# A change to a kernel

A Trainium2 kernel in raw Bass. Each change is traced through the code before it is run; then its result is given, and at the end why.

## The inputs

From the reference program:

~~~python
D_MODEL = 1024
BATCH = 1
SEQ = 256
DEPTH = 2
GRID_W = 64
CTX_LEN = 256
HEAD_DIM = 64
D_CONV = 512
CONV_K = 31
NA_HEADS = 8
NA_MAX_ROWS = 8
NA_COLS = 16
WA_HEADS = 8
WA_KV_HEADS = 2
WA_WINDOW = 128
WA_BLOCK = 128
ROPE_BASE = 10000.0
EPS = 1e-6
D_NA = NA_HEADS * HEAD_DIM
D_WA = WA_HEADS * HEAD_DIM
D_WA_KV = WA_KV_HEADS * HEAD_DIM
SPLIT_SIZES = (2 * D_CONV, D_CONV, D_NA, D_NA, D_NA, D_NA, D_WA, D_WA_KV, D_WA_KV, D_WA, 3 * D_MODEL)
D_IN = sum(SPLIT_SIZES)
SPLIT_POINTS = tuple(int(v) for v in np.cumsum(SPLIT_SIZES)[:-1])
SPLIT_STARTS = (0,) + SPLIT_POINTS
NSA_HEADS = 8
NSA_GROUPS = 2
CMP_BLOCK = 32
CMP_STRIDE = 16
CMP_HIDDEN = 256
SEL_BLOCK = 64
SEL_TOPK = 8
NSA_WINDOW = 512
SWA_HEADS = 8
SWA_GROUPS = 2
SWA_WINDOW = 128
FOX_HEADS = 8
FOX_GATE_BIAS = 3.0
Q_BLOCK = 128
REL_BUCKETS = 32
REL_MAX_DIST = 128
D_FF = 2816
N_BRANCH = 3
LN_EPS = 1e-5
DN_ALPHA = (2 * DEPTH) ** 0.25
DN_BETA = (8 * DEPTH) ** -0.25
W_A = NSA_HEADS * HEAD_DIM
def setup_inputs(seed=0):
    out = dict(first_inputs(seed))
    for name, value in second_inputs(seed + 1).items():
        if name != "x":
            out[name + "_2"] = value
    return out
def setup_inputs(seed=0):
    import zlib
    import numpy as np
    out = dict(_drawn_inputs(seed))
    spreads = {}
    factors = {'ctx': 3.548,
     'norm_g': 8.0,
     'b_ada': 5.718,
     'conv_b': 8.0,
     'cln_g': 8.0,
     'cln_b': 8.0,
     'na_q_norm': 8.0,
     'na_k_norm': 8.0,
     'na_rpb': 8.0,
     'wa_q_norm': 8.0,
     'wa_k_norm': 8.0,
     'wa_sink': 8.0,
     'cmp_pe_k_2': 8.0,
     'cmp_pe_v_2': 7.578,
     'cmp_k_w1_2': 3.358,
     'cmp_k_w2_2': 3.446,
     'swa_sinks_2': 8.0,
     'fox_b_f_2': 64.0,
     'b_gate_2': 64.0}
    for name, (base, spread) in spreads.items():
        noise = np.random.default_rng([zlib.crc32(name.encode()), seed]).standard_normal(out[name].shape)
        drawn = base * np.exp(spread * noise) if base else spread * noise
        out[name] = jnp.asarray(drawn.astype(out[name].dtype))
    for name, factor in factors.items():
        out[name] = (out[name] * factor).astype(out[name].dtype)
    return out
~~~

## The kernel

This version passes the check below. Parts that the changes do not touch are left out, as marked.

~~~python
from contextlib import ExitStack
import numpy as np
import concourse.bass as bass
from concourse import mybir
F32 = mybir.dt.float32
F32R = mybir.dt.float32r
ALU = mybir.AluOpType
ACT = mybir.ActivationFunctionType
AX = mybir.AxisListType
P = 128
D = 1024
KT = D // P
S = 256
# ... lines 14 to 22 left out
CB = 16
# ... lines 24 to 38 left out
ADA_CHUNKS = 12
ADA_FIRST = 8
# ... lines 41 to 54 left out
    at, out = 0, {}
# ... lines 56 to 67 left out
VECS, N_VEC = _columns([
# ... lines 69 to 76 left out
        self.sem, self.n = sem, 0
def build(nc, wstream, xT, ctxT, cT, consts, vecs, rpb, rel, out):
    ctx = ExitStack()
    with ctx:
        names = {}
        def sb(name, shape, dt=F32, stack=ctx, side="left"):
            names[name] = names.get(name, 0) + 1
            if names[name] > 1:
                name = f"{name}_{names[name]}"
            return stack.enter_context(nc.sbuf_tensor(name, shape, dt, side=side))
        def count(name):
            return Count(ctx.enter_context(nc.semaphore(name)))
        ring = sb("ring", [P, RING, CB * P])
        w_hi = sb("w_hi", [P, 2, CB * P], F32R)
# ... lines 91 to 98 stand in the diff
        vec = sb("vec", [P, DEPTH, N_VEC])
        psum = ctx.enter_context(nc.psum_tensor("psum", [P, 4096], F32))
        def const(name, rows=P):
            a, b = CONSTS[name]
            return cst[0:rows, a:b]
        def par(layer, name):
            a, b = VECS[name]
            return vec[:, layer, a:b]
        landed = [count("landed_even"), count("landed_odd")]
        hi_done = count("hi_done")
        split_done = count("split_done")
        chunk_done = count("chunk_done")
        acc_free = count("acc_free")
        loaded = count("loaded")
        step = count("step")
# ... lines 114 to 119 stand in the diff
        tile_done = count("tile_done")
        updated = count("updated")
        centred = count("centred")
        squared = count("squared")
        rooted = count("rooted")
        scaled_x = count("scaled_x")
        affine = count("affine")
        upper = count("upper")
        lower = count("lower")
# ... lines 129 to 144 left out
        g0 = [0]
# ... lines 146 to 152 left out
        def round_next(act, i, s):
            c = g0[0] + s + 1
            act.wait_ge(landed[c % 2].sem, 16 * (c // 2 + i + 1))
            if c > 1 or not isinstance(i, int) or i:
                act.wait_ge(chunk_done.sem, c - 1 + 2 * i)
            for half in range(2):
                round_half(act, c, i, half)
        def round_half(act, c, i, half):
            h = slice(half * HALF, (half + 1) * HALF)
            act.activation(w_hi[:, c % 2, h], ring[:, (c + 2 * i) % RING, h], ACT.Copy).then_inc(hi_done.sem, 1)
# ... lines 163 to 166 left out
        def rest_half(dve, c, i, half):
            h = slice(half * HALF, (half + 1) * HALF)
            dve.wait_ge(hi_done.sem, 2 * c + 1 + half + 4 * i)
            dve.tensor_tensor(w_lo[:, c % 2, h], ring[:, (c + 2 * i) % RING, h],
                              w_hi[:, c % 2, h].bitcast(F32), ALU.subtract).then_inc(split_done.sem, 1)
# ... lines 172 to 189 left out
        def acc(s, n, at=0):
            a = 2048 * ((g0[0] + s) % 2) + at
            return psum[:, a:a + n]
        def pe_half(pe, i, s, half):
            pe.wait_ge(split_done.sem, 2 * (g0[0] + s) + 1 + half + 4 * i)
        def pe_acc(pe, i, s):
            c = g0[0] + s
            if c > 1 or not isinstance(i, int) or i:
                pe.wait_ge(acc_free.sem, c - 1 + 2 * i)
        def three(pe, o, w_cols, c, hi, lo, first, last):
            pe.matmul(o, w_hi[:, c, w_cols], hi, start=first, stop=False)
            pe.matmul(o, w_hi[:, c, w_cols], lo, start=False, stop=False)
            return pe.matmul(o, w_lo[:, c, w_cols], hi, start=False, stop=last)
        def pe_columns(pe, i, s, hi, lo, tok, kt=KT, before=None, out=None, half_read=None):
            if out is None:
                pe_acc(pe, i, s)
                out = acc(s, CB // kt * tok)
            c = (g0[0] + s) % 2
            for m in range(CB // kt):
                for k in range(kt):
                    n = m * kt + k
                    if n % (CB // 2) == 0:
                        pe_half(pe, i, s, 2 * n // CB)
                    if before and m == 0:
                        before(k)
                    mm = three(pe, out[:, m * tok:m * tok + tok], slice(n * P, n * P + P), c, hi(k), lo(k), k == 0,
# ... lines 216 to 221 stand in the diff
            pe_half(pe, 0, 0, 1)
            for k in range(KT):
                before(k)
                for m in range(2):
                    mm = three(pe, acc(0, tok, m * 512), slice((m * KT + k) * P, (m * KT + k + 1) * P), g0[0] % 2,
                               hi(k), lo(k), k == 0, k == KT - 1)
            mm.then_inc(chunk_done.sem, 1)
        def pe_rows(pe, i, s, tok, cols):
            pe_acc(pe, i, s)
            c = (g0[0] + s) % 2
            for t in range(tok // P):
                for k in range(KT):
                    if t == 0 and k % (KT // 2) == 0:
                        pe_half(pe, i, s, 2 * k // KT)
                    o = acc(s, cols, t * 256)
                    w = slice(k * 256, k * 256 + cols)
                    hi, lo = x_hi[:, k, t * P:t * P + P], x_lo[:, k, t * P:t * P + P]
                    pe.matmul(o, hi, w_hi[:, c, w], start=k == 0, stop=False)
                    pe.matmul(o, lo, w_hi[:, c, w], start=False, stop=False)
                    mm = pe.matmul(o, hi, w_lo[:, c, w], start=False, stop=k == KT - 1)
            mm.then_inc(chunk_done.sem, 1)
        def pe_stacked(pe, i, s, o, both, first, last):
# ... lines 244 to 250 left out
            mm.then_inc(chunk_done.sem, 1)
# ... lines 252 to 255 left out
        def start_stage(c_in):
            with nc.Block() as block:
# ... lines 258 to 264 left out
                def _(act):
                    act.dma_start(c_in[:], cT).then_inc(loaded.sem, 16)
                    act.wait_ge(landed[0].sem, 16)
                    for half in range(2):
                        h = slice(half * HALF, (half + 1) * HALF)
                        act.activation(w_hi[:, 0, h], ring[:, 0, h], ACT.Copy).then_inc(hi_done.sem, 1)
                    act.wait_ge(loaded.sem, 16)
                    act.activation(c_in[:], c_in[:], ACT.Silu).then_inc(step.sem, 1)
# ... lines 273 to 290 left out
        def modulation(dve, o, b_ada, at, turned_to, m0):
# ... lines 292 to 296 left out
            dve.wait_ge(modulated.sem, m0 + 1)
            dve.tensor_tensor(o, v[:, :, 2:4], o, ALU.add).then_inc(modulated.sem, 1)
# ... lines 299 to 303 left out
        def mod_stage(mod, rows, tables):
            r0, lb, t0, m0 = rooted.n, loaded.n, rows_turned.n, modulated.n
            with nc.Block() as block:
                @block.sync
                def _(sp):
                    sp.wait_ge(read.sem, read.n + 2)
# ... lines 310 to 312 left out
                def _(pe):
                    turn_rows(pe, rows, 2 * KT, 0)
                    pe.matmul(psum[0:2 * HEADS, 2048:2048 + 511], tables[0][:], tables[1][:], start=True, stop=True
                              ).then_inc(read.sem, 1)
                @block.scalar
                def _(act):
                    inverse_root(act, psum[:, 1024:1024 + 2 * S], rs[:], eps_col, r0)
                    act.wait_ge(read.sem, read.n + 1)
                    act.activation(tables[2][:], psum[0:2 * HEADS, 2048:2048 + 511], ACT.Copy).then_inc(read.sem, 1)
# ... lines 322 to 334 left out
        def ada_stage(rows, scratch, tables):
# ... lines 336 to 339 left out
            with nc.Block() as block:
# ... lines 341 to 373 left out
                def _(act):
                    act.preload_act_table_set("natural_log")
                    for j in range(n):
                        i, s = j // 2, j % 2
                        round_next(act, i, s)
                        act.wait_ge(chunk_done.sem, g0[0] + s + 1 + 2 * i)
# ... lines 380 to 396 left out
        def inverse_root(act, mean_square, rs, eps, done):
            act.activation(rs, mean_square, ACT.Ln, bias=eps).then_inc(rooted.sem, 1)
            act.wait_ge(rooted.sem, done + 1)
# ... lines 400 to 403 left out
        def model_norm(mod, scales, scratch):
            m0, u0, l0, s0 = mixed.n, upper.n, lower.n, scaled_x.n
            def act_steps(act):
                for k in range(KT):
# ... lines 408 to 411 left out
                    o.then_inc(mixed.sem, 1)
                round_next(act, 0, 0)
            def pool_steps(pool):
                for k in range(KT):
                    pool.wait_ge(mixed.sem, m0 + k + 1)
                    pool.tensor_copy(x_hi[:, k, :], scratch(k)).then_inc(upper.sem, 1)
            def dve_steps(dve):
                for n in range(KT + 3):
# ... lines 420 to 422 left out
                    if k >= 0:
                        dve.wait_ge(upper.sem, u0 + k + 1)
                        dve.tensor_tensor(x_lo[:, k, :], scratch(k), x_hi[:, k, :].bitcast(F32), ALU.subtract
                                          ).then_inc(lower.sem, 1)
# ... lines 427 to 429 left out
            n = Norm(None, act_steps, dve_steps, lambda pe, k: pe.wait_ge(lower.sem, l0 + k + 1))
            n.pool = pool_steps
            return n
        class Moments:
# ... lines 434 to 452 left out
            def act(self, act, c):
                act.preload_act_table_set("natural_log")
                if self.more:
                    act.wait_ge(landed[c % 2].sem, 16 * (c // 2 + 1))
                    act.wait_ge(chunk_done.sem, c - 1)
# ... lines 458 to 471 left out
        def layer_norm(layer, which):
            gains, biases = par(layer, f"ln{which}_g"), par(layer, f"ln{which}_b")
            r0, s0, u0, l0 = rooted.n, scaled_x.n, upper.n, lower.n
# ... lines 475 to 477 left out
            def act_steps(act):
# ... lines 479 to 482 left out
                for k in range(KT):
                    act.wait_ge(lower.sem, l0 + k + 1)
                    act.activation(src(k), src(k), ACT.Identity, bias=biases[:, k:k + 1]).then_inc(affine.sem, 1)
            def dve_steps(dve):
                dve.wait_ge(rooted.sem, r0)
                for n in range(KT + 2):
# ... lines 489 to 492 left out
                    if 0 <= k < KT:
                        dve.wait_ge(upper.sem, u0 + k + 1)
                        dve.scalar_tensor_tensor(out=x_lo[:, k, 0:S], in0=src(k), scalar=biases[:, k:k + 1],
                                                 in1=x_hi[:, k, 0:S].bitcast(F32), op0=ALU.add, op1=ALU.subtract
                                                 ).then_inc(lower.sem, 1)
# ... lines 498 to 500 left out
            return Norm(None, act_steps, dve_steps, lambda pe, k: pe.wait_ge(lower.sem, l0 + k + 1))
# ... lines 502 to 514 left out
        class Attention:
# ... lines 516 to 589 left out
            def dve(self, dve, t):
# ... lines 591 to 625 left out
                if 0 <= v < self.U:
                    n, gate = self.steps[v]["n"], self.steps[v].get("gate")
# ... lines 628 to 634 left out
                if v in self.ends and self.halves:
                    pair = self.steps[v]["pair"]
                    hi, lo = self.dst(pair)
# ... lines 638 to 645 left out
            def act_turned(self, act, t):
                v = t - self.LAG_T
                if 0 <= v < self.U:
# ... lines 649 to 654 left out
                    act.activation(self.probT[0:w, v % self.TURNS, :, 0:n],
                                   psum[0:w, at:at + wide].rearrange("p (h k) -> p h k", h=2)[:, :, 0:n],
                                   ACT.Copy).then_inc(turned_sb.sem, 1)
            def act_exp(self, act, t):
# ... lines 659 to 672 left out
                if self.halves and v in self.ends:
                    pair = self.steps[v]["pair"]
                    hi, _lo = self.dst(pair)
                    act.wait_ge(summed.sem, self.at(summed, v))
                    act.activation(hi, self.out(pair)[:, 0:hi.shape[1]], ACT.Copy).then_inc(taken_hi.sem, 1)
        def attention_buffers(st, keys, turned_at=None, side="left"):
# ... lines 679 to 681 left out
        def merge_stage(layer, branches, y, sg, prod, op_hi, op_lo, tok, take_out, halves):
# ... lines 683 to 691 left out
            if later:
                first, gates = 2, ADA_CHUNKS - ADA_FIRST
# ... lines 694 to 705 left out
            u0, l0, m0, a0, w0 = upper.n, lower.n, mixed.n, added.n, gpart.n
# ... lines 707 to 754 left out
            with nc.Block() as block:
# ... lines 756 to 892 left out
                def _(dve):
# ... lines 894 to 898 left out
                    for j, (kind, b, i) in enumerate(seq):
# ... lines 900 to 918 left out
                        if kind == "gate":
# ... lines 920 to 923 left out
                            dve.tensor_tensor(branches[b][:, m, 0:tok], branches[b][:, m, 0:tok], prod[:, m, 0:tok],
                                              ALU.mult).then_inc(mixed.sem, 1)
                        if (kind, i) == ("merge", 0):
                            for h in range(2):
                                m = slice(2 * h, 2 * h + 2)
                                dve.wait_ge(upper.sem, u0 + per_branch * b + h + 1)
                                dve.tensor_tensor(op_lo[:, m, 0:tok], branches[b][:, m, 0:tok],
                                                  op_hi[:, m, 0:tok].bitcast(F32), ALU.subtract
                                                  ).then_inc(lower.sem, 1)
                        if kind == "proj":
# ... lines 934 to 936 left out
                            dve.wait_ge(chunk_done.sem, g0[0] + j + 1)
                            if b:
                                dve.wait_ge(mixed.sem, m0 + 2 * b + 2)
# ... lines 940 to 948 left out
                            for piece in range(2 if b else 0):
# ... lines 950 to 955 left out
                                dve.tensor_tensor(dest, dest, prod[:, m, 0:tok], ALU.add).then_inc(added.sem, 1)
# ... lines 957 to 1008 left out
        def block1(layer):
            tok = 2 * S if layer == 0 else S
            sets = tok // S
            with ExitStack() as st:
# ... lines 1013 to 1040 left out
                with ExitStack() as st2:
# ... lines 1042 to 1047 left out
                    def take_out(dve, j, i, out):
                        dve.wait_ge(chunk_done.sem, g0[0] + j + 1)
# ... lines 1050 to 1062 left out
        def glu_stage(layer, cpad, glu_gate, tok, norm, na_bias):
# ... lines 1064 to 1068 left out
            with nc.Block() as block:
# ... lines 1070 to 1080 left out
                def _(pe):
                    hi, lo = model_operand(tok)
# ... lines 1083 to 1099 left out
                def _(act):
                    norm.act(act)
                    for j in range(n):
                        if j:
                            round_next(act, j // 2, j % 2)
                        act.wait_ge(chunk_done.sem, g0[0] + j + 1)
# ... lines 1106 to 1122 left out
                def _(dve):
                    norm.dve(dve)
                    for j in range(n):
                        if j:
                            rest_next(dve, j // 2, j % 2)
                        if j >= 2:
                            m = slice(2 * j - 4, 2 * j - 2)
                            dve.wait_ge(acc_free.sem, g0[0] + j + 1)
                            for w in range(sets):
                                v = cpad[:, m, w, PAD:PAD + S]
                                dve.tensor_tensor(v, v, glu_gate[:, m, w * S:w * S + S], ALU.mult
                                                  ).then_inc(read.sem, 1)
# ... lines 1135 to 1174 left out
        def qkv_stage(layer, tok, conv, nq, nk, nv, wq, wk, wv, tmp, st):
# ... lines 1176 to 1195 left out
            with nc.Block() as block:
# ... lines 1197 to 1228 left out
                def _(act):
                    for j, (gain, t, o) in enumerate(plan):
                        round_next(act, j // 2, j % 2)
                        act.wait_ge(chunk_done.sem, g0[0] + j + 1)
                        if gain is None:
                            a = acc(j % 2, 1024).rearrange("p (t c) -> p t c", t=4)[:, :, 0:o.shape[2]]
                            act.activation(o, a, ACT.Copy).then_inc(acc_free.sem, 1)
                        else:
                            a = acc(j % 2, 2 * t).rearrange("p (m t) -> p m t", m=2)
                            act.wait_ge(read.sem, d0 + 4)
# ... lines 1239 to 1250 left out
                def _(dve):
                    first = VECS["na_q"][0]
                    for a in (0, 2):
                        dve.tensor_scalar(gains[:, a:a + 1], vec[:, layer, first + a:first + a + 1], DH ** -0.5,
                                          None, ALU.mult).then_inc(read.sem, 1)
                        dve.tensor_copy(gains[:, a + 1:a + 2], vec[:, layer, first + a + 1:first + a + 2]
                                        ).then_inc(read.sem, 1)
# ... lines 1258 to 1269 left out
                def _(pool):
                    def norm(e):
# ... lines 1272 to 1280 left out
                    def finish(e):
# ... lines 1282 to 1285 left out
                        pool.tensor_tensor(q, q, sines[:], ALU.add).then_inc(finished.sem, 1)
# ... lines 1287 to 1309 left out
        def steps_of(tok, q, k, group, vals, bias, sink, pair0):
            steps = []
            for pair in range(4):
                for tile in range(tok // P):
                    h = (2 * pair, 2 * pair + 1)
                    first = 0 if tile < 2 else S
# ... lines 1316 to 1324 left out
        def attend_both(layer, tok, conv, nq, nk, nv, na_bias, wq, wk, wv):
            with ExitStack() as st:
# ... lines 1327 to 1332 left out
                a = Attention(near + window, lambda pair: (nq, wq)[pair // 4][:, pair % 4, 0:tok],
                              attention_buffers(st, 2 * S))
                with nc.Block() as block:
# ... lines 1336 to 1340 left out
                    def _(dve):
                        cuts = [len(conv.order) - conv.LATER + round(conv.LATER * t / a.U) for t in range(a.U + 1)]
# ... lines 1343 to 1346 left out
                    @block.scalar
                    def _(act):
                        for t in range(a.length):
                            a.act_turned(act, t)
                            a.act_exp(act, t)
        for layer in range(DEPTH):
            block1(layer)
        rel_bias = sb("rel_bias", [P, 2 * HEADS, 256])
        cmp_bias = sb("cmp_bias", [P, HEADS, 2, NC_CMP])
        class RelBias:
            BANKS = (1, 2, 3, 5, 6, 7)
            def __init__(self):
                self.lb, self.f0, self.m0, self.b = loaded.n, parted.n, mixed.n, step.n
                loaded.n += 32
                parted.n += 2
                mixed.n += HEADS
                step.n += 1
            def bank(self, k):
                at = 512 * self.BANKS[k % 6]
                return psum[:, at:at + 512]
            def sync(self, sp):
                for h in (0, HEADS):
                    sp.dma_start(rel_bias[:, h:h + HEADS, :], bass.AP(
                        table.tensor, h * 511, [[1, P], [511, HEADS], [1, 256]])).then_inc(loaded.sem, 16)
            def pe(self, pe, part):
                pe.wait_ge(loaded.sem, self.lb + 32)
                for k in (range(6), range(6, 8))[part]:
                    if part:
                        pe.wait_ge(mixed.sem, self.m0 + k - 5)
                    mm = pe.matmul(self.bank(k), const("flip"), rel_bias[:, 2 * k:2 * k + 2, :], start=True, stop=True)
                mm.then_inc(parted.sem, 1)
            def dve(self, dve, part):
                dve.wait_ge(parted.sem, self.f0 + part + 1)
                for k in (range(6), range(6, 8))[part]:
                    dve.tensor_tensor(rel_bias[:, 2 * k:2 * k + 2, :], self.bank(k).rearrange("p (h k) -> p h k", h=2),
                                      const("causal" if k < 4 else "causal_band").unsqueeze(1).to_broadcast(
                                          [P, 2, 256]), ALU.add).then_inc(mixed.sem, 1)
                if part:
                    dve.wait_ge(mixed.sem, self.m0 + 4)
                    m = const("cmp_mask").rearrange("p (t c) -> p t c", t=2).unsqueeze(1).to_broadcast(
                        [P, HEADS, 2, NC_CMP])
                    dve.tensor_tensor(cmp_bias[:, :, 1, :], rel_bias[:, 0:HEADS, 31:256:16], m[:, :, 1, :], ALU.add)
                    dve.tensor_tensor(cmp_bias[:, :, 0, 0:7], rel_bias[:, 0:HEADS, 159:256:16], m[:, :, 0, 0:7],
                                      ALU.add)
                    dve.tensor_copy(cmp_bias[:, :, 0, 7:], m[:, :, 0, 7:]).then_inc(step.sem, 1)
        def ffn_stage(layer, norm, more=True, bias=None):
            lead = 2 if bias else 1
            at = S if bias else 0
            up, down = FFN_UP_CHUNKS, FFN_DOWN_CHUNKS
            order = [(m + (5 if (g0[0] + up - 1) % 2 else 1)) % KT for m in range(KT)]
            moments = Moments(order, 512 * order[0] + S, more)
            d0, v0 = tile_done.n, updated.n
# ... lines 1399 to 1404 stand in the diff
                gate = sb("gate", [P, 2, S], stack=st)
                hid = sb("hid", [P, 2, S], stack=st)
                def first(i, s):
                    return isinstance(i, int) and (i, s) == (0, 0)
                def pairs_of(eng, chunk, between=None):
                    for i in range(lead):
                        chunk(i, 0)
                        chunk(i, 1)
                        if between:
                            between(eng, i)
                    with eng.Fori(lead, up // 2) as i:
                        chunk(i, 0)
                        chunk(i, 1)
                with nc.Block() as block:
                    @block.sync
                    def _(sp):
                        if bias:
                            bias.sync(sp)
# ... lines 1423 to 1434 stand in the diff
                            pe_half(pe, up // 2 + i, s, 1)
                            pe.wait_ge(lower.sem, l0 + 2 * s + 2 + 4 * i)
                            for m in order:
                                o = psum[:, 512 * m:512 * m + S]
                                for k in range(2):
                                    kt = 4 * i + 2 * s + k
                                    b = (k * KT + m) * P
                                    mm = three(pe, o, slice(b, b + P), c, h_hi[:, kt, :], h_lo[:, kt, :], False, k == 1)
                                mm.then_inc((chunk_done if m == order[-1] else tile_done).sem, 1)
                        def chunk(i, s, start):
                            c = (g0[0] + s) % 2
                            for k in range(2):
                                pe_half(pe, up // 2 + i, s, k)
                                kt = 4 * i + 2 * s + k
                                pe.wait_ge(lower.sem, l0 + 2 * s + k + 1 + 4 * i)
                                for m in order:
                                    if start and k == 0 and m == order[-2]:
                                        pe.wait_ge(acc_free.sem, g0[0] + up)
                                    b = (k * KT + m) * P
                                    o = psum[:, 512 * m:512 * m + S]
                                    pe.matmul(o, w_hi[:, c, b:b + P], h_hi[:, kt, :], start=start and k == 0,
                                              stop=False)
                                    pe.matmul(o, w_hi[:, c, b:b + P], h_lo[:, kt, :], start=False, stop=False)
                                    mm = pe.matmul(o, w_lo[:, c, b:b + P], h_hi[:, kt, :], start=False, stop=False)
                            mm.then_inc(chunk_done.sem, 1)
                        pe.wait_ge(acc_free.sem, g0[0] + up - 1)
# ... lines 1461 to 1465 left out
                        last_chunk(down // 2, 0)
                        moments.pe(pe, tile_ready)
                    @block.scalar
                    def _(act):
                        if norm:
                            norm.act(act)
# ... lines 1472 to 1480 stand in the diff
                            round_next(act, i, 1)
                        round_next(act, (up + down) // 2, 0)
                        moments.act(act, g0[0] + up + down + 1)
                    @block.vector
                    def _(dve):
                        if norm:
                            norm.dve(dve)
# ... lines 1488 to 1497 stand in the diff
                        with dve.Fori(up // 2, (up + down) // 2) as i:
                            rest_next(dve, i, 0)
                            rest_next(dve, i, 1)
                        rest_next(dve, (up + down) // 2, 0)
                        dve.wait_ge(affine.sem, x0)
                        for n, m in enumerate(order):
                            if n < KT - 1:
                                dve.wait_ge(tile_done.sem, d0 + n + 1)
                            else:
                                dve.wait_ge(chunk_done.sem, g0[0] + up + down)
                            o = dve.scalar_tensor_tensor(out=x[:, m, 0:S], in0=x[:, m, 0:S], scalar=DN_ALPHA,
                                                         in1=psum[:, 512 * m:512 * m + S], op0=ALU.mult, op1=ALU.add)
# ... lines 1510 to 1513 left out
                        moments.dve(dve, g0[0] + up + down + 1)
                    @block.gpsimd
                    def _(pool):
                        def chunk(i, s):
                            j = 2 * i + s
                            pool.wait_ge(acc_free.sem, g0[0] + s + 1 + 2 * i)
                            pool.tensor_copy(h_hi[:, j, :], hid[:, s, :]).then_inc(upper.sem, 1)
                            pool.wait_ge(upper.sem, h0 + s + 1 + 2 * i)
                            pool.tensor_tensor(h_lo[:, j, :], hid[:, s, :], h_hi[:, j, :].bitcast(F32),
# ... lines 1523 to 1528 stand in the diff
            updated.n += KT - 1
            used(up + down)
        def mix_stage(layer):
            with ExitStack() as st:
                kv_cmp, prod = x[:, 0:4, S:], x[:, 0:4, S:]
                v_c = x[:, 4:8, S:]
                kkf = (x_hi[:, 0:4, S:], x_lo[:, 0:4, S:])
                qb = (x_hi[:, 4:8, S:], x_lo[:, 4:8, S:])
                qa = [sb("qa", [P, 4, S], F32R, stack=st) for _ in range(2)]
                v_b = sb("v_b", [P, 2, 160], stack=st, side="right")
# ... lines 1539 to 1573 left out
        def woven(steps, halves, extra=()):
            out, done = [], 0
# ... lines 1576 to 1582 left out
        def pe_half_columns(pe, j, half, hi, lo, kt, place, middle, before=None):
# ... lines 1584 to 1595 left out
        def pe_half_rows(pe, j, t, cols, middle):
# ... lines 1597 to 1601 left out
            for k in range(KT):
# ... lines 1603 to 1605 left out
                hi, lo = x_hi[:, k, t * P:t * P + P], x_lo[:, k, t * P:t * P + P]
# ... lines 1607 to 1641 left out
        def round_ahead(act, j, half):
            c = g0[0] + j + 1
            if half == 0:
                act.wait_ge(landed[c % 2].sem, 16 * (c // 2 + 1))
                act.wait_ge(chunk_done.sem, c - 1)
            round_half(act, c, 0, half)
        def attend_and_project(a, forget, plan):
# ... lines 1649 to 1654 left out
            with nc.Block() as block:
# ... lines 1656 to 1659 left out
                def _(pe):
                    hi, lo = model_operand(S)
                    split = SplitSteps(pe, a)
                    for what, j, half in items:
# ... lines 1664 to 1667 left out
                        else:
# ... lines 1669 to 1673 left out
                            if half:
                                mm.then_inc(chunk_done.sem, 1)
                @block.scalar
                def _(act):
                    def take(j):
                        kind, o, scale = plan[j]
                        act.wait_ge(chunk_done.sem, g0[0] + j + 1)
                        act.wait_ge(acc_free.sem, g0[0] + j)
                        if kind == "r":
                            act.activation(o, result(j)[:, :, 0:o.shape[2]], ACT.Copy).then_inc(acc_free.sem, 1)
                        else:
                            act.activation(o[0], result(j), ACT.Copy, scale=scale).then_inc(upper.sem, 1)
# ... lines 1686 to 1712 left out
        def attend_and_merge(a, branches, y, sg, prod, bias, moments):
# ... lines 1714 to 1720 left out
            u0, l0, a0, p0 = upper.n, lower.n, added.n, parted.n
# ... lines 1722 to 1731 left out
            with nc.Block() as block:
# ... lines 1733 to 1736 left out
                def _(pe):
                    hi, lo = model_operand(S)
                    split = SplitSteps(pe, a)
                    for what, j, half in items:
# ... lines 1741 to 1752 left out
                        elif kind == "out":
                            def y_made(k):
                                if k in (0, 4, 6) and i == 0:
                                    pe.wait_ge(lower.sem, l0 + (0, 4, 6).index(k) + 1)
# ... lines 1757 to 1760 left out
                        if half:
                            mm.then_inc(chunk_done.sem, 1)
# ... lines 1763 to 1766 left out
                def _(act):
                    def y_upper(m):
                        act.activation(x_hi[:, m, 0:S], y[:, m, :], ACT.Copy, scale=0.5).then_inc(upper.sem, 1)
                    def take(j):
                        kind, b, i = seq[j]
                        if kind == "merge":
                            act.wait_ge(chunk_done.sem, g0[0] + j + 1)
# ... lines 1774 to 1784 left out
                    def half_chunk(j, half):
# ... lines 1786 to 1788 left out
                        if (j, half) == (last_proj, 1):
                            act.wait_ge(chunk_done.sem, g0[0] + j)
# ... lines 1791 to 1795 left out
                def _(dve):
                    def y_lower(part, m):
                        dve.wait_ge(upper.sem, u0 + part + 1)
                        dve.scalar_tensor_tensor(out=x_lo[:, m, 0:S], in0=y[:, m, :], scalar=0.5,
                                                 in1=x_hi[:, m, 0:S].bitcast(F32), op0=ALU.mult, op1=ALU.subtract
                                                 ).then_inc(lower.sem, 1)
                    def take(j):
                        kind, b, i = seq[j]
                        if kind == "out":
                            xs = x[:, 2 * i:2 * i + 2, 0:S]
                            dve.wait_ge(chunk_done.sem, g0[0] + j + 1)
                            dve.scalar_tensor_tensor(out=xs, in0=xs, scalar=DN_ALPHA,
                                                     in1=acc(j, 2 * S).rearrange("p (m t) -> p m t", m=2),
                                                     op0=ALU.mult, op1=ALU.add).then_inc(acc_free.sem, 1)
# ... lines 1810 to 1812 left out
                        dve.wait_ge(chunk_done.sem, g0[0] + j + 1)
# ... lines 1814 to 1822 left out
                        for piece in range(2 if b else 0):
# ... lines 1824 to 1829 left out
                            dve.tensor_tensor(dest, dest, prod[:, m, :], ALU.add).then_inc(added.sem, 1)
# ... lines 1831 to 1845 left out
                    for m in range(2):
                        xs = x[:, KT - 2 + m, 0:S]
                        dve.wait_ge(*((tile_done.sem, tile_done.n + 1), (chunk_done.sem, g0[0] + n))[m])
                        dve.scalar_tensor_tensor(out=xs, in0=xs, scalar=DN_ALPHA, in1=acc(n - 1, S, 512 * m),
                                                 op0=ALU.mult, op1=ALU.add).then_inc((updated, acc_free)[m].sem, 1)
# ... lines 1851 to 1859 left out
        def project_and_compress(layer, plan, norm, kkc, vc, v_b, gates, st):
            flat = sb("flat", [P, 4, CMP_T // 2, NC_CMP], stack=st)
            sb("half_line", [P, HALF_LINE], stack=st)
            both = sb("both", [P, 2, CMP_T // 2, P], F32R, stack=st)
# ... lines 1864 to 1877 left out
            with nc.Block() as block:
                @block.sync
                def _(sp):
                    def double(t, done):
                        sp.dma_start(t[high, 0:4:2], t[low, 0:4:2]).then_inc(done.sem, 16)
                        sp.dma_start(t[low, 1:4:2], t[high, 1:4:2]).then_inc(done.sem, 16)
# ... lines 1884 to 1931 left out
                def _(act):
                    norm.act(act)
                    for j, (kind, o, scale) in enumerate(plan):
                        if j:
                            round_next(act, j // 2, j % 2)
                        act.wait_ge(chunk_done.sem, g0[0] + j + 1)
                        act.wait_ge(acc_free.sem, g0[0] + j)
                        a = result(j)
                        if kind == "r":
                            act.activation(o, a[:, :, 0:o.shape[2]], ACT.Copy).then_inc(acc_free.sem, 1)
                        elif kind == "kk":
                            act.activation(o[0], a, ACT.Copy, scale=scale).then_inc(upper.sem, 1)
                        else:
                            t = o if kind == "kv" else o[0]
                            act.activation(t[low, 0:4:2], a[low], ACT.Copy).then_inc(copied.sem, 1)
                            act.activation(t[high, 1:4:2], a[high], ACT.Copy
                                           ).then_inc((acc_free if kind == "kv" else upper).sem, 1)
                        if j == 4:
                            act.wait_ge(read.sem, rb + 16)
                            act.wait_ge(gpart.sem, gb + 1)
                            for w in range(2):
                                for g in range(2):
                                    act.activation(both[:, w, :, g * NC_CMP:(g + 1) * NC_CMP], flat[:, 2 * w + g, :, :],
                                                   ACT.Copy).then_inc(hpart.sem, 1)
                    for j in range(m):
# ... lines 1957 to 1960 left out
                        if j % 2:
                            act.wait_ge(chunk_done.sem, g0[0] + n + j + 1)
# ... lines 1963 to 2103 left out
        def nsa_steps(qs, kkc, kks, kkw, v_sw, vc, gates):
            steps = []
            for pair in range(4):
                g = pair // 2
                h = (2 * pair, 2 * pair + 1)
                for qt in range(2):
                    common = dict(q=[a[:, pair, qt * P:qt * P + P] for a in qs], at=qt * P, pair=pair)
                    def gate(n):
# ... lines 2112 to 2115 left out
                    for n, kk in enumerate((kks, kkw)):
                        steps.append(dict(common, k=[a[:, g, 0:P * (qt + 1)] for a in kk], n=P * (qt + 1),
# ... lines 2118 to 2120 left out
                                          first=False, last=n == 1, gate=gate(n + 1)))
# ... lines 2122 to 2210 left out
        at, main = n, 0
        for b, (gate, proj) in zip((1, 2, 0), ((N_GATE, "w_proj_b"), (W_GATE, "w_proj_c"), (A_GATE, "w_proj_a"))):
# ... lines 2213 to 2346 left out
~~~

## The check

Each version is built for the chip and then run in the instruction-level simulator with its race detector on. The run must end, and the outputs must be finite and agree with the reference within bounds. A version can fail by a data race, a semaphore race, a deadlock, NaN or inf, wrong values, a read of memory that it has not written, or a refusal by the build. The simulator fills memory that was never written with NaN and refuses most reads of bytes that still belong to an earlier tile.

## Change 1, to the kernel above

~~~diff
--- before.py
+++ after.py
@@ -91,8 +91,8 @@
         w_lo = sb("w_lo", [P, 2, CB * P], F32R)
         x = sb("x", [P, KT, 2 * S])
         sb("half_line", [P, HALF_LINE])
-        x_hi = sb("x_hi", [P, KT, 2 * S], F32R)
-        x_lo = sb("x_lo", [P, KT, 2 * S], F32R)
+        x_both = sb("x_both", [P, 2, KT, 2 * S], F32R)
+        x_hi, x_lo = x_both[:, 0], x_both[:, 1]
         sb("half_line", [P, HALF_LINE])
         sb("quarter_line", [P, HALF_LINE // 2], side="right")
         cst = sb("cst", [P, N_RESIDENT])
@@ -114,6 +114,8 @@
         read = count("read")
         mixed = count("mixed")
         gpart = count("gpart")
+        gate_summed = count("gate_summed")
+        up_summed = count("up_summed")
         hpart = count("hpart")
         lpart = count("lpart")
         conv_step = count("conv_step")
@@ -216,6 +218,22 @@
                                k == kt - 1)
                     if half_read and n == CB // 2 - 1:
                         mm.then_inc(half_read.sem, 1)
+            mm.then_inc(chunk_done.sem, 1)
+        def pe_both_halves(pe, i, s, at, before=None):
+            c = (g0[0] + s) % 2
+            pe_acc(pe, i, s)
+            if before:
+                pe_half(pe, i, s, 1)
+            for n in range(CB):
+                k, m = divmod(n, 2) if before else (n % KT, n // KT)
+                if before:
+                    before(k)
+                elif k == 0:
+                    pe_half(pe, i, s, m)
+                w = slice((m * KT + k) * P, (m * KT + k + 1) * P)
+                o = acc(s, 2 * S, 2 * S * m)
+                pe.matmul(o, w_hi[:, c, w], x_both[:, :, k, at:at + S], start=k == 0, stop=False)
+                mm = pe.matmul(o[:, 0:S], w_lo[:, c, w], x_hi[:, k, at:at + S], start=False, stop=k == KT - 1)
             mm.then_inc(chunk_done.sem, 1)
         def pe_side_by_side(pe, hi, lo, before, tok=S):
             pe_acc(pe, 0, 0)
@@ -1399,6 +1417,7 @@
             def tile_ready(n):
                 return (updated.sem, v0 + n + 1) if n < KT - 1 else (acc_free.sem, g0[0] + up + down)
             r0, h0, l0, x0 = read.n, upper.n, lower.n, affine.n
+            gs0, us0 = gate_summed.n, up_summed.n
             with ExitStack() as st:
                 h_hi = sb("h_hi", [P, FT, S], F32R, stack=st)
                 h_lo = sb("h_lo", [P, FT, S], F32R, stack=st)
@@ -1423,12 +1442,8 @@
                         each_chunk(sp, min(up + down, CHUNKS + 1 - RING - g0[0]), lambda i, s: load_one(sp, i, s))
                     @block.tensor
                     def _(pe):
-                        hi, lo = (lambda k: x_hi[:, k, at:at + S]), (lambda k: x_lo[:, k, at:at + S])
                         def up_chunk(i, s):
-                            if norm and first(i, s):
-                                pe_side_by_side(pe, hi, lo, lambda k: norm.before(pe, k))
-                            else:
-                                pe_columns(pe, i, s, hi, lo, S)
+                            pe_both_halves(pe, i, s, at, norm and first(i, s) and (lambda k: norm.before(pe, k)))
                         pairs_of(pe, up_chunk, bias and bias.pe)
                         def last_chunk(i, s):
                             c = (g0[0] + s) % 2
@@ -1472,9 +1487,8 @@
                         def chunk(i, s):
                             if not (norm and first(i, s)):
                                 round_next(act, i, s)
-                            act.wait_ge(chunk_done.sem, g0[0] + s + 1 + 2 * i)
-                            act.wait_ge(acc_free.sem, g0[0] + s - 1 + 2 * i)
-                            act.activation(gate[:, s, :], acc(s, S), ACT.Silu).then_inc(read.sem, 1)
+                            act.wait_ge(gate_summed.sem, gs0 + s + 1 + 2 * i)
+                            act.activation(gate[:, s, :], gate[:, s, :], ACT.Silu).then_inc(read.sem, 1)
                         pairs_of(act, chunk)
                         with act.Fori(up // 2, (up + down) // 2) as i:
                             round_next(act, i, 0)
@@ -1488,10 +1502,14 @@
                         def chunk(i, s):
                             if not (norm and first(i, s)):
                                 rest_next(dve, i, s)
+                            dve.wait_ge(lower.sem, l0 + s - 1 + 2 * i)
+                            dve.wait_ge(chunk_done.sem, g0[0] + s + 1 + 2 * i)
+                            for o, at_, done in ((gate, 0, gate_summed), (hid, 2 * S, up_summed)):
+                                dve.tensor_tensor(o[:, s, :], acc(s, S, at_), acc(s, S, at_ + S), ALU.add
+                                                  ).then_inc(done.sem, 1)
+                            dve.wait_ge(up_summed.sem, us0 + s + 1 + 2 * i)
                             dve.wait_ge(read.sem, r0 + s + 1 + 2 * i)
-                            dve.wait_ge(lower.sem, l0 + s - 1 + 2 * i)
-                            up_at = 512 if norm and first(i, s) else S
-                            dve.scalar_tensor_tensor(out=hid[:, s, :], in0=acc(s, S, up_at), scalar=0.5,
+                            dve.scalar_tensor_tensor(out=hid[:, s, :], in0=hid[:, s, :], scalar=0.5,
                                                      in1=gate[:, s, :], op0=ALU.mult, op1=ALU.mult
                                                      ).then_inc(acc_free.sem, 1)
                         pairs_of(dve, chunk, bias and bias.dve)
@@ -1523,6 +1541,8 @@
                                                ALU.subtract).then_inc(lower.sem, 1)
                         pairs_of(pool, chunk)
             read.n += up
+            gate_summed.n += up
+            up_summed.n += up
             upper.n += up
             lower.n += up
             tile_done.n += KT - 1
~~~

### Trace

1. The hunks, in order.
 - `x_hi` and `x_lo` become views of one `x_both` [P, 2, KT, 2S] F32R buffer.
 - New counters: `gate_summed`, `up_summed`.
 - New `pe_both_halves`: one 512-column matmul of `w_hi` against hi and lo, and one 256-column matmul of `w_lo` against hi, into `acc(s, 2 * S, 2 * S * m)`.
 - `ffn_stage` takes the bases `gs0` and `us0`.
 - `up_chunk` calls the new routine in place of `pe_side_by_side` and `pe_columns`.
 - ACT waits on `gate_summed` and applies Silu to `gate` in place.
 - DVE adds two PSUM halves into `gate`, then into `hid`, then multiplies.
 - The counter bases advance by `up`.

2. Space and views. The old pair took 2·8·512·4 = 32768 bytes per partition, and so does `x_both`. `x_both[:, 0]` is [P, KT, 2S], so later indices such as `x_hi[:, k, t * P:t * P + P]` keep their shape. The names keep their writers. The allocation does not grow, and two semaphores are added.

3. The matmul. `x_both[:, :, k, at:at + S]` is [P, 2, 256], 512 moving columns. The output `o` is 512 fp32, or 2048 bytes, which is one bank. `a = 2048 * (c % 2) + 512 * m`, so an even chunk uses bank 0 for gate and bank 1 for up; an odd chunk uses banks 4 and 5.
 With start at k=0, the first matmul clears the whole bank and sets all 512 columns. The `w_lo` matmul then adds into columns 0 to 255. The sum of both halves is hi·hi + lo·hi + hi·lo, the same three products as `three`.
 With `before`, n runs k, m = divmod(n, 2), alternating banks 0 and 1, or 4 and 5; each bank has its own start. Two open groups lie in two banks, so neither clears the other.
 The upper half never sees a stop flag. The Trainium skill's PSUM page says that `last_mm` has no observable effect, so the values do not turn on that.

4. The PE waits. Is the split half waited on? Without `before`, n=0 waits for half 0 and n=8 for half 1. Weight columns (m·8+k)·128 put m=0 in the first half and m=1 in the second, so each wait covers its reads. With `before`, half 1 is waited on once, which also covers half 0 in the counter. `pe_acc` waits for acc_free ≥ c-1, which frees the buffer of chunk c-2.

5. The handoff DVE to ACT to DVE, with s=0, i=0: DVE waits for `chunk_done` ≥ g0+1, writes `gate[:, 0]`, giving gs0+1, and `hid[:, 0]`, giving us0+1. ACT waits gs0+1 and writes Silu in place, giving r0+1. DVE waits us0+1 and r0+1 and multiplies, giving acc_free+1.
 At i=1, s=0 the targets are gs0+3, us0+3 and r0+3, the third chunk, so the counts agree. At i=up/2-1, s=1 they reach base+up, and the closing `+= up` lines match.
 Can `gate[:, s]` or `hid[:, s]` be overwritten early? `lower` ≥ l0+s-1+2i means the Pool has finished the chunk two back, and Pool waited for acc_free from the multiply that read both. That closes it. ACT's dropped acc_free wait is replaced by this chain.

6. The two adds: `dve.tensor_tensor(o[:, s, :], acc(s, S, at_), acc(s, S, at_ + S), ALU.add`. Both inputs are PSUM. The Trainium skill's PSUM page says that a VectorE instruction takes at most one tensor input from PSUM and that a second one reads as zeros with no error. On the chip the hi·lo product would then vanish from both sums, which leaves a small error of the F32R split. Whether the builder or the simulator objects is not shown. This stays a standing fault of uncertain form.

7. Does any other user of PSUM count on banks 1 and 5? `RelBias` has `BANKS = (1, 2, 3, 5, 6, 7)`, and `pairs_of(pe, up_chunk, bias and bias.pe)` runs `bias.pe` between the leading pairs. The old `pe_columns` wrote `acc(s, CB // kt * tok)` = 512 columns, bank 0 or 4 only, so the relative-bias work had the other six banks to itself. The new layout puts every up sum in bank 1 or 5.

8. Running the bias stage by hand. PE: chunk(0,0), chunk(0,1), `bias.pe(0)`, chunk(1,0), chunk(1,1), `bias.pe(1)`.
 `bias.pe(0)` waits only `pe.wait_ge(loaded.sem, self.lb + 32)`, a DMA count. It then writes bank 1 (k=0) and bank 5 (k=3) with start=True.
 DVE meanwhile must read chunk(0,1)'s up sum from `acc(s, S, 512)`, which is bank 1 or 5, only after `chunk_done` ≥ g0+2. PE raises that on the last matmul of chunk(0,1) and goes straight on to the bias matmuls. No acc_free wait stands between them. The one that would order them, c-1 in `pe_acc`, belongs to chunk(1,0), later in the queue.
 So PE writes the bank which DVE has yet to read, with nothing ordering the two.

9. The reverse direction. DVE order is chunk(0,0), chunk(0,1), `bias.dve(0)`, chunk(1,0). `bias.dve(0)` reads `self.bank(0)` in bank 1 and `bank(3)` in bank 5 after `parted`.
 PE's chunk(1,0) waits for acc_free of chunk(0,0) and its split half, neither raised by the reads in `bias.dve`, then writes its up sum into bank 1 or 5. On PE, `mixed`, which those reads raise, is waited on only in part 1, by k=6 and k=7. The bias matrices and the up sums can overwrite each other both ways.

10. Is the path taken? `lead = 2 if bias else 1` and the class serve it; the printed lines do not show the call. `RelBias` has no other visible purpose than the hook in `ffn_stage`, and its `BANKS` leaves out exactly 0 and 4, the old chunk banks.

11. Weighing. The handoffs and space hold. The two-PSUM adds drop a term on the chip, though a refusal by the build is not supported by the printed rule. The overlap of banks 1 and 5 with the relative-bias matmuls is unordered on any schedule, so the race detector should stop there first. Forecast: a PSUM data race in the FFN that carries the bias.

Verdict before the run: it fails with a data race (chance of passing: 5 in 100).

### Result

The version was refused by the build.

~~~text
AssertionError: tensor_tensor: in0 and in1 cannot both be in PSUM; an instruction reads at most one non-scalar input from PSUM (copy one to SBUF first)
  line 1498, in ffn_stage: @block.vector
  line 1515, in _: pairs_of(dve, chunk, bias and bias.dve)
  line 1430, in pairs_of: chunk(i, 0)
  line 1508, in chunk: dve.tensor_tensor(o[:, s, :], acc(s, S, at_), acc(s, S, at_ + S), ALU.add
~~~

## Trying a fix

Step 6 found it: at line 1508 `in0` and `in1` are both `acc` slices. One half needs an SBUF copy, awaited before the add. Steps 7 to 9 need `RelBias` off banks 1 and 5; `order` must also end with both banks of the last up chunk.

~~~diff
--- before.py
+++ after.py
@@ -1373,5 +1373,5 @@
         cmp_bias = sb("cmp_bias", [P, HEADS, 2, NC_CMP])
         class RelBias:
-            BANKS = (1, 2, 3, 5, 6, 7)
+            BANKS = (2, 3, 6, 7)
             def __init__(self):
                 self.lb, self.f0, self.m0, self.b = loaded.n, parted.n, mixed.n, step.n
@@ -1381,5 +1381,5 @@
                 step.n += 1
             def bank(self, k):
-                at = 512 * self.BANKS[k % 6]
+                at = 512 * self.BANKS[k % 4]
                 return psum[:, at:at + 512]
             def sync(self, sp):
@@ -1389,12 +1389,12 @@
             def pe(self, pe, part):
                 pe.wait_ge(loaded.sem, self.lb + 32)
-                for k in (range(6), range(6, 8))[part]:
+                for k in (range(4), range(4, 8))[part]:
                     if part:
-                        pe.wait_ge(mixed.sem, self.m0 + k - 5)
+                        pe.wait_ge(mixed.sem, self.m0 + k - 3)
                     mm = pe.matmul(self.bank(k), const("flip"), rel_bias[:, 2 * k:2 * k + 2, :], start=True, stop=True)
                 mm.then_inc(parted.sem, 1)
             def dve(self, dve, part):
                 dve.wait_ge(parted.sem, self.f0 + part + 1)
-                for k in (range(6), range(6, 8))[part]:
+                for k in (range(4), range(4, 8))[part]:
                     dve.tensor_tensor(rel_bias[:, 2 * k:2 * k + 2, :], self.bank(k).rearrange("p (h k) -> p h k", h=2),
                                       const("causal" if k < 4 else "causal_band").unsqueeze(1).to_broadcast(
@@ -1412,5 +1412,5 @@
             at = S if bias else 0
             up, down = FFN_UP_CHUNKS, FFN_DOWN_CHUNKS
-            order = [(m + (5 if (g0[0] + up - 1) % 2 else 1)) % KT for m in range(KT)]
+            order = [(m + (6 if (g0[0] + up - 1) % 2 else 2)) % KT for m in range(KT)]
             moments = Moments(order, 512 * order[0] + S, more)
             d0, v0 = tile_done.n, updated.n
@@ -1488,5 +1488,5 @@
                             if not (norm and first(i, s)):
                                 round_next(act, i, s)
-                            act.wait_ge(gate_summed.sem, gs0 + s + 1 + 2 * i)
+                            act.wait_ge(gate_summed.sem, gs0 + 2 * s + 2 + 4 * i)
                             act.activation(gate[:, s, :], gate[:, s, :], ACT.Silu).then_inc(read.sem, 1)
                         pairs_of(act, chunk)
@@ -1506,7 +1506,10 @@
                             dve.wait_ge(chunk_done.sem, g0[0] + s + 1 + 2 * i)
                             for o, at_, done in ((gate, 0, gate_summed), (hid, 2 * S, up_summed)):
-                                dve.tensor_tensor(o[:, s, :], acc(s, S, at_), acc(s, S, at_ + S), ALU.add
+                                dve.tensor_copy(o[:, s, :], acc(s, S, at_ + S)).then_inc(done.sem, 1)
+                            for o, at_, done, d in ((gate, 0, gate_summed, gs0), (hid, 2 * S, up_summed, us0)):
+                                dve.wait_ge(done.sem, d + 2 * s + 1 + 4 * i)
+                                dve.tensor_tensor(o[:, s, :], acc(s, S, at_), o[:, s, :], ALU.add
                                                   ).then_inc(done.sem, 1)
-                            dve.wait_ge(up_summed.sem, us0 + s + 1 + 2 * i)
+                            dve.wait_ge(up_summed.sem, us0 + 2 * s + 2 + 4 * i)
                             dve.wait_ge(read.sem, r0 + s + 1 + 2 * i)
                             dve.scalar_tensor_tensor(out=hid[:, s, :], in0=hid[:, s, :], scalar=0.5,
@@ -1542,6 +1545,6 @@
                         pairs_of(pool, chunk)
             read.n += up
-            gate_summed.n += up
-            up_summed.n += up
+            gate_summed.n += 2 * up
+            up_summed.n += 2 * up
             upper.n += up
             lower.n += up
~~~

Each add now reads one PSUM half and one SBUF copy; both sum counters advance by two per chunk, and waits and bases follow. `RelBias` rotates four free banks, with reuse waiting on the read four steps back. `order` leaves banks 0 and 1, or 4 and 5, to the end, where the `order[-2]` wait guards both. The main risks are the left-out `Moments` placement, which moves with `order[0]`, and a simulator objection to the missing stop flag. Chance of passing: 82 in 100.

The patched version passed the check.

The run confirms the copy, the doubled counts and all the mends together; none was tested alone, and the patched version was not run on a chip. The patch cures the refused adds and keeps the 512-column matmul. It gives up two bias banks: k=4 and k=5 now wait on `mixed`. ACT could have made the copies instead. The forecast names the left-out `Moments` placement as a risk; the run raised no fault there.

## Why change 1 failed

The rule is in the message, and the Trainium skill's PSUM page states it too: a VectorE instruction takes at most one tensor input from PSUM. Before the change, `scalar_tensor_tensor` read one PSUM slice and took `gate` from SBUF.

A second rule lies behind the moved banks: a PSUM bank that another engine reads may be rewritten in the same quadrants only after a wait or a barrier that covers its last read. Before the change `pe_columns` wrote banks 0 and 4 alone, which `RelBias` leaves out, and `pe_acc` waits before they are written again.

On a chip. The build refuses this version, so no program exists and nothing reaches a chip.

The trace in hindsight. Steps 6 and 11 went wrong. Step 6 quoted the very line and the rule, then followed it to "a small error of the F32R split" and called it "a standing fault of uncertain form". Step 11 dropped it because "a refusal by the build is not supported by the printed rule". But the check lists a refusal by the build among the failures, and both operands are plainly PSUM in the first `chunk(i, 0)`. A fault that the build can see from the operands comes before any race, which needs a program that runs.

The overlap in banks 1 and 5 from steps 7 to 9 follows from the printed waits, but the refusal came first and the patched version moves `RelBias` off those banks, so no run shows it as a race. Step 8 names the wrong wait: `pe_acc` of chunk(1,0) waits for g0+1, the multiply of chunk(0,0), and the wait for chunk(0,1), g0+2, belongs to chunk(1,1); its conclusion stands.

Step 7 also stopped at `RelBias` and missed the down sums: `order` began at bank 5 or 1, where the last up chunk's up sum lies after the change, while PE waits for `g0[0] + up` on `acc_free` only before `order[-2]`. The patched version begins `order` at 6 or 2. Step 10 calls banks 0 and 4 "the old chunk banks", which overlooks that `pe_side_by_side`, whose call the change replaced, also used offset 512 for the first chunk under `norm`.

To carry over. When a change gives a VectorE instruction two tensor inputs, check the memory of both first. At most one may lie in PSUM, and pointer scalars do not count. Here the build refused a `tensor_tensor` with two, and a refusal comes ahead of any race that the same change may hold.
